# A change to a kernel

A Trainium2 kernel in raw Bass. Each change is traced through the code before it is run; then its result is given, and at the end why.

## The inputs

From the reference program:

~~~python
D_MODEL = 1024
BATCH = 1
SEQ = 1024
DEPTH = 1
CONV_WIDTH = D_MODEL // 2
RWKV_WIDTH = D_MODEL - CONV_WIDTH
RWKV_HEAD = 64
RWKV_HEADS = RWKV_WIDTH // RWKV_HEAD
CONV_K = 31
DECAY_LORA = 64
A_LORA = 64
GATE_LORA = 160
D_FF = 2816
FFN_CONV_K = 3
N_RWKV_IN = 3 * RWKV_WIDTH + DECAY_LORA + A_LORA + GATE_LORA
N_IN = 2 * CONV_WIDTH + N_RWKV_IN
RWKV_SPLITS = (RWKV_WIDTH, 2 * RWKV_WIDTH, 3 * RWKV_WIDTH,
               3 * RWKV_WIDTH + DECAY_LORA, 3 * RWKV_WIDTH + DECAY_LORA + A_LORA)
RMS_EPS = 1e-6
LN_EPS = 1e-5
LNX_EPS = 64e-5
DEPTH_2 = 2
HEAD_DIM = 64
ATTN_WIDTH = D_MODEL
N_Q_HEADS = ATTN_WIDTH // HEAD_DIM
N_KV_HEADS = N_Q_HEADS // 4
Q_PER_KV = N_Q_HEADS // N_KV_HEADS
KV_WIDTH = N_KV_HEADS * HEAD_DIM
WINDOW = 128
ATTN_BLOCK = 128
D_INNER = D_MODEL
SSM_HEAD_DIM = 64
N_SSM_HEADS = D_INNER // SSM_HEAD_DIM
N_SSM_GROUPS = 2
SSM_HEADS_PER_GROUP = N_SSM_HEADS // N_SSM_GROUPS
D_STATE = 128
CONV_WIDTH_2 = 4
CHUNK = 128
RMS_EPS_2 = 1e-5
def setup_inputs(seed=0):
    out = dict(first_inputs(seed))
    for name, value in second_inputs(seed + 1).items():
        if name != "x":
            out[name + "_2"] = value
    return out
def setup_inputs(seed=0):
    import zlib
    import numpy as np
    out = dict(_drawn_inputs(seed))
    spreads = {}
    factors = {'mix_post_g': 3.131,
     'conv_dw_b': 6.601,
     'conv_ln_g': 3.947,
     'conv_ln_b': 8.0,
     'w2': 4.409,
     'k_k': 4.347,
     'k_a': 3.777,
     'lnx_g': 5.781,
     'lnx_b': 8.0,
     'ffn_pre_g': 2.762,
     'ffn_post_g': 3.897,
     'ffn_dw_b': 6.919,
     'conv_b_2': 5.768,
     'd_skip_2': 2.752,
     'ssm_norm_w_2': 8.0,
     'sinks_2': 5.386}
    for name, (base, spread) in spreads.items():
        noise = np.random.default_rng([zlib.crc32(name.encode()), seed]).standard_normal(out[name].shape)
        drawn = base * np.exp(spread * noise) if base else spread * noise
        out[name] = __import__('jax').numpy.asarray(drawn.astype(out[name].dtype))
    for name, factor in factors.items():
        out[name] = (out[name] * factor).astype(out[name].dtype)
    return out
~~~

## The kernel

This version passes the check below. Parts that the changes do not touch are left out, as marked.

~~~python
from collections import namedtuple
from contextlib import ExitStack
import numpy as np
import concourse.bass as bass
from concourse import mybir
F32 = mybir.dt.float32
F32R = mybir.dt.float32r
ACT = mybir.ActivationFunctionType
ALU = mybir.AluOpType
AX = mybir.AxisListType.X
P = 128
T = 1024
D = 1024
TT = T // P
KT = D // P
NH = T // 2
# ... lines 17 to 20 left out
HD = 64
# ... lines 22 to 26 left out
D_FF = 2816
FT = D_FF // P
RMS_EPS, LN_EPS, LNX_EPS, RMS_EPS_2 = 1e-6, 1e-5, 64e-5, 1e-5
DECAY = float(np.exp(-0.5))
LAYERS = 2
QH, KVH = 16, 4
KVW = KVH * HD
DI = 1024
SH = DI // HD
# ... lines 36 to 39 left out
XT = XBC // P
# ... lines 41 to 65 left out
def shape_constants():
# ... lines 67 to 69 left out
    parts = {
# ... lines 71 to 85 left out
def alloc(m, ctx, name, shape, dtype=F32):
    m.tensors += 1
    return ctx.enter_context(m.nc.sbuf_tensor(f"{name}_sb{m.tensors}", shape, dtype))
# ... lines 89 to 94 left out
        self.ctx = ExitStack()
        self.tensors = 0
        self.phases = 0
        self.used = []
# ... lines 99 to 101 left out
    m.PS = m.ctx.enter_context(nc.psum_tensor("PS", [P, 8, 512], F32))
# ... lines 103 to 119 left out
def phase(m, names):
    m.phases += 1
    handles = [m.nc.alloc_semaphore(f"{n}_{m.phases}") for n in names.split()]
    m.used += handles
    return namedtuple("Signals", names)(*handles)
def recycle(m):
    m.nc.clear_and_free_semaphores(m.used)
    m.used = []
# ... lines 128 to 131 left out
        self.m, self.s, self.sub, self.slots, self.bank, self.row = m, s, sub, slots, bank, row
# ... lines 133 to 171 left out
    def __init__(self, m, src, norm, HH, HL, X, ev, ada_room=None):
        self.m, self.src, self.norm, self.HH, self.HL = m, src, norm, HH, HL
        self.X, self.ev = X, ev.rearrange("p (a b) -> p a b", a=2)
        self.s = s = phase(m, self.signals + (self.ada_signals if ada_room else ""))
        self.x_in = [s.in0, s.in1, s.in2, s.in3, s.in4, s.in5, s.in6, s.in7]
        self.ada = AdaRows(m, s, norm, ada_room[:-1], KT - 1, ada_room[-1]) if ada_room else None
        self.rstd, self.eps = m.small[:, TT:2 * TT], m.small[:, 2 * TT:2 * TT + 1]
# ... lines 179 to 184 left out
    def sync(self, sp, first_weights=None):
# ... lines 186 to 276 left out
def half_product(m, pe, WH, WL, HH, HL, bank, half, ready=None):
# ... lines 278 to 284 left out
def in_projection(m, MIX, RKQ, V, LO, WA, G2, HH, HL, h):
    nc, t, PS = m.nc, m.t, m.PS
    with ExitStack() as ctx:
        RAW = alloc(m, ctx, "w_raw", [P, 2, KT, P])
        WH = alloc(m, ctx, "w_high", [P, 2, KT, P], F32R)
        WL = alloc(m, ctx, "w_low", [P, 2, KT, P], F32R)
# ... lines 291 to 293 left out
        raw_in = [s.raw0, s.raw1]
# ... lines 295 to 300 left out
        N = len(jobs)
# ... lines 302 to 381 left out
        def _(dve):
# ... lines 383 to 398 left out
            for n, (kind, i) in enumerate(jobs):
# ... lines 400 to 408 left out
                elif kind in ("rkv", "lora"):
                    at = i if kind == "rkv" else 12 + i
                    r = rows((kind, i))
                    dst = rkv(i)[:, 1:T] if kind == "rkv" else LO[0:r, i, 1:T]
# ... lines 413 to 420 left out
def mixing_operands(m, MIX, RKQ, LO, WA, GM, G2, A, CS, PC, bonus, LB):
    nc, t, PS = m.nc, m.t, m.PS
    QW = 2 * P
    SLOTS = 3
    with ExitStack() as ctx:
# ... lines 426 to 430 left out
        SLOT = alloc(m, ctx, "ada_slots", [P, SLOTS, 2 * D])
# ... lines 432 to 442 left out
        eps = m.small[:, 0:1]
        both = m.small[:, 32:32 + 2 * KT]
        rows = lambda g: slice(32 * g, 32 * g + 32)
        part = lambda g: slice(QW * g, QW * (g + 1))
# ... lines 447 to 450 left out
        def _(sp):
            def load(j):
                k = j % KT
                if j < KT:
                    src, dst = t.ada_w[k * P:(k + 1) * P, 3 * D:5 * D], SLOT[:, j % SLOTS]
                else:
                    src = t.ada_w[k * P:(k + 1) * P].rearrange("p (a n) -> p a n", n=D)[:, 2:6:3]
                    dst = SLOT[:, j % SLOTS].rearrange("p (a n) -> p a n", a=2)
# ... lines 459 to 636 left out
        def _(dve):
            v = nc.vector
            def first(q):
# ... lines 640 to 712 left out
def rwkv_recurrence(m, RKQ, V, A, PC, LO, G2, bonus, MIX, LB):
    nc, t, PS = m.nc, m.t, m.PS
    with ExitStack() as ctx:
# ... lines 716 to 723 left out
        S = alloc(m, ctx, "state", [P, 3, CT, HD])
# ... lines 725 to 742 left out
        steps = [("PB", 2, "dve", 1.2), ("N", 2, "dve", 0.6), ("TRa", 2, "act", 1.8), ("SQ1a", 1, "dve", 1.0),
# ... lines 744 to 752 left out
        for k in range(TT + 2):
            at, g, used = k * whole / 2, k % 2, {b: -1 for b in range(4)}
# ... lines 755 to 771 left out
        count, filled, emptied, before, last_in, done = {"act": 0, "dve": 0}, {}, {}, {}, {}, 0
# ... lines 773 to 797 left out
        def _(pe):
# ... lines 799 to 806 left out
            for k, g, name, eng, banks in plan:
# ... lines 808 to 816 left out
                if name in ("TRa", "TRb"):
                    if name == "TRa" and k >= 2:
                        pe.wait_ge(s.bonus, k - 1)
                    for i in range(2):
                        for f in range(CT):
                            src = ((V[:, f], A[:, f]) if name == "TRa" else
# ... lines 823 to 1036 left out
        def _(dve):
# ... lines 1038 to 1059 left out
            after = {"AP1": y_variance, "AP2": y_normed, "F2": y_gated}
# ... lines 1061 to 1109 left out
def out_projection(m, tiles, w, GM, X, dst):
    nc, t, PS = m.nc, m.t, m.PS
    with ExitStack() as ctx:
        WH = alloc(m, ctx, "wo_high", [P, KT, D], F32R)
        WL = alloc(m, ctx, "wo_low", [P, KT, D], F32R)
        RAW = alloc(m, ctx, "wo_raw", [P, 2, D])
# ... lines 1116 to 1120 left out
        raw_in = [s.raw0, s.raw1]
        block = ctx.enter_context(nc.Block())
        ss, rstd, eps = m.small[:, 0:TT], m.small[:, TT:2 * TT], m.small[:, 2 * TT:2 * TT + 1]
# ... lines 1124 to 1138 left out
        def _(pe):
# ... lines 1140 to 1145 left out
            for q in range(KT):
                pe.wait_ge(s.low, q + 1)
                pe.wait_ge(s.wlow, q + 1)
                for k in range(G):
                    for half in range(2):
                        last = product(k, q, half)
                    if q == KT - 1:
                        last.then_inc(s.prod, 1)
                if q < KT - 1:
                    last.then_inc(s.used, 1)
            pe.wait_ge(s.prod, G)
            pe.sem_inc(s.used, 1)
            for k in range(G, TT):
                pe.wait_ge(s.ps_free, k - G + 1)
                for q in range(KT):
                    if k == G:
                        pe.wait_ge(s.low, KT + q + 1)
                    for half in range(2):
                        last = product(k, q, half)
                last.then_inc(s.prod, 1)
        @block.scalar
        def _(act):
            def part(n):
                g, q = n // KT, n % KT
                if g:
                    act.wait_ge(s.used, q + 1)
                if q >= CT and not g:
                    i = q - CT
                    nc.scalar.activation(tiles[q], tiles[q], ACT.Silu, scale=m.col("conv_ln_g", i),
                                         bias=m.col("conv_ln_b", i)).then_inc(s.gate, 1)
                    act.wait_ge(s.gate, i + 1)
                nc.scalar.copy(TH[:, q], tiles[q][:, g * NH:(g + 1) * NH]).then_inc(s.high, 1)
            for q in range(KT):
                act.wait_ge(raw_in[q % 2], 16 * (q // 2 + 1))
                nc.scalar.copy(WH[:, q], RAW[:, q % 2]).then_inc(s.whigh, 1)
                part(q)
            act.wait_ge(s.eps, 1)
            for q in range(KT):
                part(KT + q)
            for k in range(TT):
                act.wait_ge(s.prod, k + 1)
# ... lines 1187 to 1189 left out
                nc.scalar.activation(rstd[:, k:k + 1], ss[:, k:k + 1], ACT.Sqrt, scale=1.0 / D, bias=eps
                                     ).then_inc(s.rooted, 1)
        @block.vector
        def _(dve):
            v = nc.vector
            def rest(n):
                g, q = n // KT, n % KT
                if g:
                    dve.wait_ge(s.used, q + 1)
                dve.wait_ge(s.high, n + 1)
                v.tensor_tensor(TL[:, q], tiles[q][:, g * NH:(g + 1) * NH], TH[:, q], ALU.subtract).then_inc(s.low, 1)
            v.memset(eps, RMS_EPS).then_inc(s.eps, 1)
            for q in range(KT):
                dve.wait_ge(s.whigh, q + 1)
                v.tensor_tensor(WL[:, q], RAW[:, q % 2], WH[:, q], ALU.subtract).then_inc(s.wlow, 1)
                rest(q)
            for q in range(KT):
                rest(KT + q)
            dve.wait_ge(s.x_in, 16)
            for k in range(TT):
                dve.wait_ge(s.rooted, k + 1)
                v.reciprocal(rstd[:, k:k + 1], rstd[:, k:k + 1]).then_inc(s.done, 1)
                dve.wait_ge(s.done, 2 * k + 1)
                v.scalar_tensor_tensor(out=tmp[:, k % 2], in0=bank2(m, k % G), scalar=rstd[:, k:k + 1],
# ... lines 1214 to 1220 stand in the diff
        WH = alloc(m, ctx, "up_high", [P, 2, KT, P], F32R)
        WL = alloc(m, ctx, "up_low", [P, 2, KT, P], F32R)
        Z = alloc(m, ctx, "z", [P, 2, T])
        s = phase(m, "raw0 raw1 raw_free ready high split tile_done ps_free tap2 chain silu mid")
        raw_in = [s.raw0, s.raw1]
        block = ctx.enter_context(nc.Block())
        col = lambda name, at: m.cols[:, bass.ds(at + COLS[name][0], 1)]
        @block.sync
        def _(sp):
            h.sync(sp)
            sp.sem_inc(s.raw_free, 2)
            with sp.Fori(0, FT // 2) as i:
                at = [[sp.snap(i * 2 * P + j * P + c * D_FF) for c in range(2)] for j in range(2)]
                for j in range(2):
                    for c in range(2):
# ... lines 1236 to 1241 stand in the diff
            with pool.Fori(0, FT // 2) as i:
                for j in range(2):
                    for c in range(2):
                        pool.wait_ge(raw_in[c], i * 32 + 16 * j + 16)
                        pool.wait_ge(s.tile_done, i * 4 + 2 * j + c + 1)
                        pool.sem_inc(s.ready, 1)
                        nc.gpsimd.tensor_copy(WH[:, c], RAW[:, c]).then_inc(s.high, 1)
                        pool.wait_ge(s.high, i * 4 + 2 * j + c + 1)
# ... lines 1250 to 1255 stand in the diff
            h.tensor(pe, 1)
            pe.wait_ge(h.s.low, KT)
            pe.wait_ge(h.s.low_dve, KT)
            pe.sem_inc(s.tile_done, 2)
            with pe.Fori(0, FT // 2) as i:
                for j in range(2):
                    for c in range(2):
                        n = 2 * j + c
                        pe.wait_ge(s.split, i * 4 + n + 1)
                        pe.wait_ge(s.ps_free, i * 4 + n + 1)
                        half_product(m, pe, WH[:, c], WL[:, c], HH, HL, 2 * n, 0)
                        half_product(m, pe, WH[:, c], WL[:, c], HH, HL, 2 * n + 1, 1).then_inc(s.tile_done, 1)
        @block.scalar
        def _(act):
            h.scalar(act)
            with act.Fori(0, FT // 2) as i:
                for j in range(2):
                    act.wait_ge(s.mid, i * 2 + j + 1)
                    for c in range(2):
                        ch = i * 2 + (j + c * FT)
                        act.wait_ge(s.tile_done, i * 4 + 2 * j + c + 1 + 2)
                        nc.scalar.activation(Z[:, c], bank2(m, 2 * j + c), ACT.Identity,
                                             scale=col("ffn_w", i * 6 + (j + c * FT) * 3 + 2), bias=col("ffn_b", ch)
# ... lines 1279 to 1282 left out
        def _(dve):
# ... lines 1284 to 1287 left out
            with dve.Fori(0, FT // 2) as i:
                for j in range(2):
                    for c in range(2):
                        n = 2 * j + c
                        dve.wait_ge(s.tap2, i * 4 + n + 1)
                        for tap in (1, 2):
                            z = Z[:, c, tap:T]
                            ins = v.scalar_tensor_tensor(out=z, in0=bank2(m, n)[:, 0:T - tap],
                                                         scalar=col("ffn_w", i * 6 + (j + c * FT) * 3 + 2 - tap),
                                                         in1=z, op0=ALU.mult, op1=ALU.add)
                            if tap == 1:
                                ins.then_inc(s.chain, 1)
                                dve.wait_ge(s.chain, i * 4 + n + 1)
                        ins.then_inc(s.ps_free, 1)
                    dve.wait_ge(s.silu, i * 2 + j + 1)
# ... lines 1303 to 1322 stand in the diff
        steps = [(half, q) for half in range(2) for q in range(FT)]
# ... lines 1324 to 1361 stand in the diff
                        pe.wait_ge(s.moved, k + 1)
                    last = product(i, k)
                    if i == FT - 1:
                        last.then_inc(s.prod, 1)
                if i != FT - 1:
                    last.then_inc(s.used, 1)
# ... lines 1368 to 1374 stand in the diff
                    last = product(i, k)
                last.then_inc(s.prod, 1)
        @block.scalar
        def _(act):
            def high(i):
                if i >= SLOTS:
                    act.wait_ge(s.used, i - SLOTS + 1)
                nc.scalar.copy(MH[:, i % SLOTS], MID[:, steps[i][1]]).then_inc(s.high, 1)
            for i in range(FT):
                high(i)
            for k in range(TT):
                act.wait_ge(s.prod, k + 1)
                nc.scalar.copy(F[:, k], PS[:, k, :]).then_inc(s.moved, 1)
                if k % 2:
                    high(FT + k // 2)
            for i in range(FT + TT // 2, 2 * FT):
                high(i)
            act.wait_ge(s.eps, 1)
            act.wait_ge(s.moved, TT)
            act.wait_ge(s.low, 2 * FT)
            junk = MID[:, TT, 0:NH]
            for k in range(TT):
                if k:
                    act.wait_ge(s.sq, k)
                nc.scalar.activation(junk, F[:, k], ACT.Square, accum_out=ss[:, k:k + 1]).then_inc(s.sq, 1)
            act.wait_ge(s.sq, TT)
            nc.scalar.activation(base[:, 0:TT], ss[:, 0:TT], ACT.Identity, scale=1.0 / D, bias=eps).then_inc(s.based, 1)
            act.wait_ge(s.based, 1)
            for k in range(TT):
                act.wait_ge(s.prod, TT + k + 1)
                act.wait_ge(s.sq, TT + k)
                nc.scalar.activation(junk, PS[:, k, :], ACT.Square, accum_out=ss[:, TT + k:TT + k + 1]
                                     ).then_inc(s.sq, 1)
                act.wait_ge(s.sq, TT + k + 1)
                nc.scalar.activation(rstd[:, k:k + 1], ss[:, TT + k:TT + k + 1], ACT.Sqrt, scale=1.0 / D,
                                     bias=base[:, k:k + 1]).then_inc(s.rooted, 1)
        @block.vector
        def _(dve):
            v = nc.vector
            v.memset(eps, RMS_EPS).then_inc(s.eps, 1)
            for i, (half, q) in enumerate(steps):
                dve.wait_ge(s.high, i + 1)
                v.tensor_tensor(ML[:, i % SLOTS], MID[:, q], MH[:, i % SLOTS], ALU.subtract).then_inc(s.low, 1)
            dve.wait_ge(s.x_in, 16)
            dve.wait_ge(s.moved, TT)
            dve.wait_ge(s.sq, TT)
            for k in range(TT):
                scaled = MID[:, TT + 1 + k % 2]
                dve.wait_ge(s.rooted, k + 1)
                v.reciprocal(rstd[:, k:k + 1], rstd[:, k:k + 1]).then_inc(s.inverse, 1)
                dve.wait_ge(s.inverse, k + 1)
                v.scalar_tensor_tensor(out=scaled[:, NH:D], in0=PS[:, k, :], scalar=rstd[:, k:k + 1],
                                       in1=GM[:, NH:D], op0=ALU.mult, op1=ALU.mult)
                v.scalar_tensor_tensor(out=scaled[:, 0:NH], in0=F[:, k], scalar=rstd[:, k:k + 1], in1=GM[:, 0:NH],
                                       op0=ALU.mult, op1=ALU.mult).then_inc(s.scaled, 1)
                dve.wait_ge(s.scaled, k + 1)
                v.tensor_tensor(X[:, k], X[:, k], scaled, ALU.add).then_inc(s.out, 1)
class Ahead:
    def __init__(self, m, raw, layer, w, at):
        self.raw = raw
        self.src = w[:, at:at + P].rearrange("(k p) n -> p k n", p=P)
        self.ahead_in = m.nc.alloc_semaphore(f"ahead_in_{layer}")
    def load(self, sp):
        sp.dma_start(self.raw, self.src).then_inc(self.ahead_in, 16)
# ... lines 1439 to 1446 left out
class TurnedIn:
    def __init__(self, m, HH, HL):
        self.m, self.HH, self.HL = m, HH, HL
# ... lines 1450 to 1464 left out
    def scalar(self, act):
        for n in range(2 * KT):
            act.wait_ge(self.s.turned, n + 1)
            self.m.nc.scalar.copy(self.HH[self.at(n)], self.m.PS[:, n % 4, :]).then_inc(self.s.high, 1)
    def vector(self, dve):
        for n in range(2 * KT):
            dve.wait_ge(self.s.high, n + 1)
            self.m.nc.vector.tensor_tensor(self.HL[self.at(n)], self.m.PS[:, n % 4, :], self.HH[self.at(n)],
                                           ALU.subtract).then_inc(self.s.low, 1)
class StepSizes:
    def __init__(self, m, ctx, dt_bias, a_log, DT, NA, EI, DE, CD, DA, rows_d):
        self.m, self.dt_bias, self.a_log, self.rows_d = m, dt_bias, a_log, rows_d
        self.DT, self.NA, self.EI, self.DE, self.CD, self.DA = DT, NA, EI, DE, CD, DA
# ... lines 1478 to 1484 left out
    def scalar_raw(self, act):
# ... lines 1486 to 1489 left out
        nc.scalar.activation(self.tmp[:, 0], self.DT[:], ACT.Abs).then_inc(s.e, 1)
        act.wait_ge(s.e, 2)
        nc.scalar.activation(self.tmp[:, 1], self.tmp[:, 0], ACT.Exp, scale=-1.0).then_inc(s.e, 1)
    def scalar_sums(self, act):
        s, nc = self.s, self.m.nc
        act.wait_ge(s.sums, 1)
        nc.scalar.activation(self.EI[:], self.sums, ACT.Exp).then_inc(s.ex, 1)
        nc.scalar.mul(self.NA[:], self.sums, -1.0).then_inc(s.acs, 1)
    def scalar_ends(self, act):
        s, nc = self.s, self.m.nc
        act.wait_ge(s.last, 1)
        nc.scalar.activation(self.CD[:], self.ends, ACT.Exp).then_inc(s.ex, 1)
# ... lines 1502 to 1507 left out
    def vector(self, dve):
        s, v = self.s, self.m.nc.vector
        do = Chain(dve, s.chain)
        ax, e, sv, z, poly = (self.tmp[:, i] for i in range(5))
        by_head = lambda ap: ap.rearrange("p (c h) -> p c h", h=SH)
        every = lambda row: row.unsqueeze(1).to_broadcast([P, TT, SH])
        dve.wait_ge(s.par_in, 32)
        v.tensor_tensor(by_head(self.DT[:]), by_head(self.DT[:]), every(self.rows[:, 0]), ALU.add).then_inc(s.ab, 1)
# ... lines 1516 to 1525 left out
        do(v.scalar_tensor_tensor(out=self.DT[:], in0=self.DT[:], scalar=0.0, in1=poly, op0=ALU.max, op1=ALU.add))
        do(v.scalar_tensor_tensor(out=by_head(self.DA[:]), in0=by_head(self.DT[:]), scalar=-1.0,
                                  in1=every(self.rows[:, 1]), op0=ALU.mult, op1=ALU.mult))
        dve.wait_ge(s.acs, 1)
        dve.wait_ge(s.last, 1)
        dve.wait_ge(s.ex, 2)
        v.tensor_tensor(self.DE[:], self.ends, self.NA[:], ALU.add).then_inc(s.ex, 1)
    def tensor_sums(self, pe):
        pe.wait_ge(self.s.chain, 5 + 2 * 7 + 3)
        pe.matmul(self.sums, self.m.const("tri"), self.DA[:], start=True, stop=True).then_inc(self.s.sums, 1)
    def tensor_ends(self, pe):
# ... lines 1537 to 1543 stand in the diff
        KH = land.YS
        V = alloc(m, ctx, "v", [P, TT, KVW])
        RAW = land.XB[:].rearrange("p a k n -> p (a k n)").rearrange("p (s k n) -> p s k n", s=3, k=KT)
        WH = alloc(m, ctx, "w_high", [P, 2, KT, P], F32R)
        WL = alloc(m, ctx, "w_low", [P, 2, KT, P], F32R)
        ST = alloc(m, ctx, "staged", [P, 2, T])
        BIAS = land.AA[:].rearrange("p a (g b) n -> p a g (b n)", g=G4)
        SC = alloc(m, ctx, "scores", [P, 2, G4, 2 * P])
        PT = alloc(m, ctx, "probs_turned", [P, 2, 2, G4 * P])
        SK = alloc(m, ctx, "sinks", [P, QH])
# ... lines 1554 to 1557 left out
        s = phase(m, "raw0 raw1 raw2 split wchain tile act_free dve_free tap silu stage0 stage1 bias0 bias1 sink_in "
                     "swapped scored biased neg exps rden chain probs turned moved0 moved1 outed gated "
                     "stored small small_free")
        raw_in, stage, bias_in = [s.raw0, s.raw1, s.raw2], [s.stage0, s.stage1], [s.bias0, s.bias1]
        block = ctx.enter_context(nc.Block())
        units = [(g, nb) for g in range(KVH) for nb in range(TT)]
        N = len(units)
        lo = lambda nb: P if nb == 0 else 0
        first = [("k", 0), ("k", 1), ("v", 0), ("v", 1), ("dt", 0), ("q", 0), ("q", 1), ("za", 0), ("za", 1)]
        rest = [("xbc", i) for i in range(XT)] + [("zs", i) for i in range(KT)]
        beside = []
        for g in range(KVH):
            ahead = [] if g == KVH - 1 else [("q", 2 * g + 2), ("q", 2 * g + 3), ("za", 2 * g + 2), ("za", 2 * g + 3)]
# ... lines 1571 to 1577 left out
        slot = {job: j % 2 for j, job in enumerate(staged)}
        before = {job: sum(o[0] in ("xbc", "zs") for o in staged[:j] if slot[o] == slot[job])
                  for j, job in enumerate(staged)}
# ... lines 1581 to 1589 left out
        def _(sp):
            step.sync(sp)
            sp.dma_start(SK[:], sinks.to_broadcast([P, QH])).then_inc(s.sink_in, 16)
            for n, (kind, i) in enumerate(jobs):
                if n >= 3:
                    sp.wait_ge(s.split, n - 2)
                at = column[kind] + i * P
                if n:
                    sp.dma_start(RAW[:, n % 3], w[:, at:at + P].rearrange("(k p) n -> p k n", p=P)
                                 ).then_inc(raw_in[n % 3], 16)
# ... lines 1600 to 1608 left out
            def first_weights(i):
                at = 2 * i * P
                sp.dma_start(land.pieces[:, 2 * i:2 * i + 2], w_out[at:at + 2 * P, 0:NH].rearrange("(q p) n -> p q n", p=P)
                             ).then_inc(land.first_in[i], 16)
# ... lines 1613 to 1720 left out
        def _(pool):
            def split(n):
                raw = RAW[:, n % 3] if n else primed.raw
                if n:
                    pool.wait_ge(raw_in[n % 3], 16 * (n // 3 + (n % 3 > 0)))
                else:
                    pool.wait_ge(primed.ahead_in, 16)
                if n >= 2:
                    pool.wait_ge(s.tile, n - 1)
                nc.gpsimd.tensor_copy(WH[:, n % 2], raw).then_inc(s.wchain, 1)
                pool.wait_ge(s.wchain, n + 1)
                nc.gpsimd.tensor_tensor(WL[:, n % 2], raw, WH[:, n % 2], ALU.subtract).then_inc(s.split, 1)
# ... lines 1733 to 1743 left out
        def _(act):
            def store(job):
                dst = (xbc_d if job[0] == "xbc" else gate_d)[job[1]]
                act.dma_start(dst, ST[:, slot[job]]).then_inc(stage[slot[job]], 16)
            def store_attention(g):
                act.wait_ge(s.gated, TT * (g + 1))
                act.dma_start(attn_d[2 * g:2 * g + 2].rearrange("k p t -> p k t"),
                              AT[:, 2 * (g % 2):2 * (g % 2) + 2]).then_inc(s.stored, 16)
            def store_last_attention(part):
                g, at = KVH - 1, slice(part * NH, (part + 1) * NH)
                act.wait_ge(s.gated, TT * g + (part + 1) * TT // 2)
                act.dma_start(attn_d[2 * g:2 * g + 2, :, at].rearrange("k p t -> p k t"),
                              AT[:, 2 * (g % 2):2 * (g % 2) + 2, at]).then_inc(
                                  (land.half_stored, land.rest_stored)[part], 16)
            silus = [0]
            def evacuate(n):
                kind, i = jobs[n]
                act.wait_ge(s.tile, n + 1)
                src = bank2(m, pair(n))
                if kind in ("v", "dt", "xbc", "zs"):
                    st = ST[:, slot[kind, i]]
                    if before[kind, i]:
# ... lines 1766 to 1771 stand in the diff
                    g = i // 2
                    if g >= 2:
                        act.wait_ge(s.scored, TT * (g - 1))
                    nc.scalar.copy(QT[:, i % 4], src).then_inc(s.act_free, 1)
                elif kind == "za":
                    g = i // 2
                    if g >= 2:
                        act.wait_ge(s.stored, 16 * (g - 1))
                    nc.scalar.activation(AT[:, i % 4], src, ACT.Silu).then_inc(s.act_free, 1)
                elif kind in ("v", "dt"):
                    nc.scalar.copy(st, src).then_inc(s.act_free, 1)
                elif kind == "zs":
                    nc.scalar.activation(st, src, ACT.Silu).then_inc(s.act_free, 1)
                    act.wait_ge(s.act_free, act_jobs.index((kind, i)) + 1)
                    store((kind, i))
                else:
                    ch = layer * XT + i
                    nc.scalar.activation(st, src, ACT.Identity, bias=m.col("conv_b_2", ch),
                                         scale=m.col("conv_w_2", ch * CK2 + CK2 - 1)).then_inc(s.tap, 1)
            def finish(n):
                job = jobs[n]
                if job[0] == "xbc":
                    act.wait_ge(s.dve_free, dve_jobs.index(job) + 1)
                    nc.scalar.activation(ST[:, slot[job]], ST[:, slot[job]], ACT.Silu).then_inc(s.silu, 1)
# ... lines 1796 to 1843 left out
            act.wait_ge(step.s.row_out, 16)
        @block.vector
        def _(dve):
# ... lines 1847 to 1870 left out
            def inverse(u):
# ... lines 1872 to 1874 left out
            def taps(n):
                kind, i = jobs[n]
                if kind != "xbc":
                    return
                dve.wait_ge(s.tap, dve_jobs.index((kind, i)) + 1)
# ... lines 1880 to 1887 left out
            def gate(u):
# ... lines 1889 to 1897 left out
            step.vector(dve)
            dve.wait_ge(s.sink_in, 16)
            for u in range(N + 1):
                if u < N:
                    bias(u)
                if u:
                    move1(u - 1)
                if u < N:
                    inverse(u)
                if u:
                    taps(F + u - 1)
                    gate(u - 1)
# ... lines 1910 to 1916 stand in the diff
    UNITS, FREE = 4 * TT, 2 * TT + 2
    with ExitStack() as ctx:
        XB, AA, YS, raw = land.XB, land.AA, land.YS, land.pieces
        RS = alloc(m, ctx, "inverse_rms", [P, 2, HD])
        ZS = alloc(m, ctx, "z_gate", [P, KT, P])
        YT = alloc(m, ctx, "y_turned", [P, 2, KT, P])
        E = alloc(m, ctx, "decays", [P, SLOTS, SH, P])
# ... lines 1924 to 1931 left out
        WH = alloc(m, ctx, "w_high", [P, WS, NH], F32R)
        RAW = alloc(m, ctx, "w_raw", [P, 4, NH])
        WL = alloc(m, ctx, "w_low", [P, WS, NH], F32R)
        skip, skip_col = skip[:, 0], skip[:, 1, 0:KT]
        Y, S = YS[:, 0:2], YS[:, 2:4]
# ... lines 1937 to 1939 left out
        eps, ln_eps = m.small[:, 40:41], m.small[:, 41:42]
        s = phase(m, "skip_in row_in0 row_in1 row_in2 z_in x_in0 x_in1 x_in2 raw0 raw1 raw2 raw3 "
                     "b x yo st yd ss spread er_in rates kept cb moved small skipped joined xdt xde yo_out st_out y gate grown floored exps masked "
                     "squared rooted inverse normed y_out0 y_out1 high low prod added "
                     "wfirst whigh wchain wsplit piece ln_in centre root chain out stored")
        row_in, xb_in, aa_in, first_in = [s.row_in0, s.row_in1, s.row_in2], land.xb_in, land.aa_in, land.first_in
        x_in, raw_in, y_out = [s.x_in0, s.x_in1, s.x_in2], [s.raw0, s.raw1, s.raw2, s.raw3], [s.y_out0, s.y_out1]
# ... lines 1947 to 1953 left out
        before = lambda u: u - 1 if u < FREE else u - 3
        def unit(u):
            part, k = u // TT, u % TT
            return part // 2, part % 2, k
        def slot_empty(eng, i):
            j, q = (i - WS) // KT, (i - WS) % KT
            if q == KT - 1:
                eng.wait_ge(s.prod, TT * (j + 1))
# ... lines 1962 to 1966 left out
        part = lambda h: slice(h % 2 * HD, (h % 2 + 1) * HD)
# ... lines 1968 to 1970 left out
        def _(sp):
            def rows(c):
                sp.dma_start(E[:, c % SLOTS], rows_d[c * SH:(c + 1) * SH].unsqueeze(0).to_broadcast([P, SH, P])
                             ).then_inc(row_in[c % SLOTS], 16)
            def rate_rows(c):
# ... lines 1976 to 1978 left out
                for a in range(2):
                    sp.dma_start(ER[part(a)], pairs[a:a + 1].to_broadcast([HD, KT, P])).then_inc(s.er_in, 16)
            def inputs(c):
                sp.dma_start(XB[:, c % 2], chunk(xbc_d[:, :, cols(c)])).then_inc(xb_in[c % 2], 16)
            def gates(c):
                if c:
                    sp.wait_ge(s.gate, c)
                sp.dma_start(ZS[:], chunk(gate_d[:, :, cols(c)])).then_inc(s.z_in, 16)
            def residual(i):
                a, b = RESIDUAL[i:i + 2]
                sp.dma_start(X[:, a:b], src[a * P:b * P].rearrange("(k p) n -> p k n", p=P)).then_inc(x_in[i], 16)
            def piece_of(i):
                part, q = i // KT, i % KT
                row, half = part // 2 * KT + q, part % 2
                return w[row * P:(row + 1) * P, half * NH:(half + 1) * NH]
            def weights(i):
                if i >= KT + 4:
                    sp.wait_ge(s.wsplit, i - KT - 3)
                sp.dma_start(RAW[:, i % 4], piece_of(i)).then_inc(raw_in[i % 4], 16)
# ... lines 1998 to 2003 stand in the diff
            rows(1)
            residual(1)
            rate_rows(1)
            for signal, count in gates_stored:
                sp.wait_ge(signal, count)
            for i in range(KT, KT + 4):
                weights(i)
            rows(2)
            gates(0)
            sp.wait_ge(land.rest_stored, 16)
            residual(2)
            for c in range(TT):
# ... lines 2016 to 2028 left out
                for i in {0: range(KT + 4, WS + 4), 2: range(WS + 4, WS + KT + 4),
                          6: range(WS + KT + 4, WS + 2 * KT + 4)}.get(c, ()):
                    weights(i)
            store(TT - 1)
            sp.dma_start(LN[:, 0], ln_g.to_broadcast([P, D])).then_inc(s.ln_in, 16)
            sp.dma_start(LN[:, 1], ln_b.to_broadcast([P, D])).then_inc(s.ln_in, 16)
            if ahead:
                ahead.load(sp)
            for i in range(WS + 2 * KT + 4, 4 * KT):
# ... lines 2038 to 2045 stand in the diff
            def fill(n):
                for _ in range(n):
                    u, q = pieces.pop(0)
                    k = u % TT
                    i = u // TT * KT + q
                    if q == 0:
                        pe.wait_ge(s.low, u + 1)
# ... lines 2053 to 2059 left out
                    for a, b in ((AH, WH), (AH, WL), (AL, WH)):
                        last = pe.matmul(PS[:, bank(u), :], a[:, u % 2, q], b[:, i % WS],
                                         start=q == 0 and a is AH and b is WH, stop=q == KT - 1 and a is AL)
                    if q == KT - 1:
                        last.then_inc(s.prod, 1)
                    elif k == TT - 1:
                        last.then_inc(s.piece, 1)
            def b_and_cb(c):
                pe.wait_ge(xb_in[c % 2], 16 * (c // 2 + 1))
                if c:
                    pe.wait_ge(s.moved, c)
# ... lines 2071 to 2090 left out
            def to_state(c):
                pe.wait_ge(s.moved, c + 1)
# ... lines 2093 to 2157 left out
        def _(pool):
            def split(i):
# ... lines 2160 to 2195 left out
        def _(act):
# ... lines 2197 to 2206 left out
            def high(u):
# ... lines 2208 to 2213 left out
            def first(i):
# ... lines 2215 to 2299 left out
        def _(dve):
            v = nc.vector
            def low(u):
# ... lines 2303 to 2316 left out
            def first(i):
# ... lines 2318 to 2355 left out
            def gate(c):
# ... lines 2357 to 2392 left out
            for c in range(TT):
# ... lines 2394 to 2402 left out
                if c < TT - 1:
                    dve.wait_ge(s.st, c + 1)
                    after = S[:, (c + 1) % 2]
# ... lines 2406 to 2409 left out
                    else:
                        dve.wait_ge(s.wfirst, KT)
                        v.tensor_copy(after, PS[:, X_ST, :].rearrange("p a b -> p (a b)")).then_inc(s.st_out, 1)
# ... lines 2413 to 2428 left out
                low(a + 2)
# ... lines 2430 to 2433 left out
                gate(c)
            add(FREE - 1)
            low(FREE + 1)
            add(FREE)
            invert(TT - 1)
            low(FREE + 2)
            add(FREE + 1)
            normalise(TT - 1)
            for u in range(FREE + 2, UNITS):
                if u + 1 < UNITS:
                    low(u + 1)
                add(u)
                k = u - (UNITS - TT)
                if k >= 0:
                    centre(k)
# ... lines 2449 to 2455 stand in the diff
        with ExitStack() as mixing:
            MIX = alloc(m, mixing, "mix", [P, CT, T])
            V = alloc(m, mixing, "values", [P, CT, T])
            with ExitStack() as operands:
                WA = on_the_right(m, operands, "lora_w", [P, CW])
                G2 = on_the_right(m, operands, "g2", [P, 2, CW])
                LO = alloc(m, operands, "lora", [P, 3, T])
                RKQ = alloc(m, operands, "rkq", [P, 3 * CT, T])
                with ExitStack() as parts:
                    HH = alloc(m, parts, "h_high", [P, KT, T], F32R)
                    with ExitStack() as early:
                        ADA = alloc(m, early, "ada_rows", [P, KT, T])
                    HL = alloc(m, parts, "h_low", [P, KT, T], F32R)
                    slots = [flat(at[:, 2 * i:2 * i + 2]) for at, n in ((MIX, 2), (RKQ[:, 2 * CT:3 * CT], 2), (ADA, 4))
                             for i in range(n)]
                    h = NormedIn(m, t.x, 0, HH, HL, RKQ[:, 0:TT], V[:, 0], slots + [V[:, 1, 0:512]])
                    in_projection(m, MIX, RKQ, V, LO, WA, G2, HH, HL, h)
                m.HT = alloc(m, operands, "HT", [P, KT, T])
                with ExitStack() as inner:
                    LB = alloc(m, inner, "ln_wide", [P, T])
                    PC = alloc(m, inner, "chunk_decay", [P, CT, T // CH])
                    bonus = alloc(m, inner, "bonus", [P, TT * RH])
                    mixing_operands(m, MIX, RKQ, LO, WA, GM, G2, m.HT[:, 0:CT], m.HT[:, CT:2 * CT], PC,
                                    bonus, LB)
                    rwkv_recurrence(m, RKQ, V, m.HT[:, 0:CT], PC, LO, G2, bonus, MIX, LB)
            tiles = [V[:, q] for q in range(CT)] + [MIX[:, q] for q in range(CT)]
            out_projection(m, tiles, t.w_out, GM[0], alloc(m, mixing, "x_tokens", [P, TT, D]), x_mid)
        recycle(m)
        with ExitStack() as ctx:
# ... lines 2485 to 2493 stand in the diff
    attn_d, xbc_d, gate_d = scratch("attn", KT), scratch("xbc", XT), scratch("gate", KT)
    y_d = scratch("state_out", KT)
    rows_d = m.nc.dram_tensor(f"running_sums_{i}", (TT * SH, P), F32, kind="Internal").ap()
    with ExitStack() as whole:
        DT, DA, NA, EI, DE, CD = (alloc(m, whole, n, [P, TT * SH]) for n in ("dt", "dta", "na", "ei", "de", "cd"))
        XB = alloc(m, whole, "xbc", [P, 2, XT, P])
        AA = alloc(m, whole, "attn_raw", [P, 2, KT, P])
        YS = alloc(m, whole, "y_and_state", [P, 4, DI])
        with ExitStack() as ctx:
            HH, HL = (alloc(m, ctx, n, [P, KT, T], F32R) for n in ("x_high", "x_low"))
            land = Landing(m, XB, AA, YS)
# ... lines 2505 to 2525 stand in the diff
    a = {k: _np.ascontiguousarray(v) for k, v in inputs.items()}
    column = lambda v: v.reshape(-1, P).T
    taps = lambda w: _np.transpose(w.reshape(w.shape[0], -1, P), (2, 1, 0)).reshape(P, -1)
    mu = _np.zeros((15 * P,), a["rwkv_mu"].dtype)
    mu[:a["rwkv_mu"].shape[1]] = a["rwkv_mu"][0]
    ada = a["ada_b"][0].reshape(6, D)
    parts = {
# ... lines 2533 to 2538 left out
        "conv_b_2": _np.concatenate([column(a["conv_b_2"][i]) for i in range(LAYERS)], axis=1),
        "norm_w_2": _np.concatenate([column(a["ssm_norm_w_2"][i]) for i in range(LAYERS)], axis=1),
        "conv_w_2": _np.concatenate([taps(a["conv_w_2"][i]) for i in range(LAYERS)], axis=1),
    }
    consts, alibi = shape_constants()
    arrays = {
        "cols": _np.ascontiguousarray(_np.concatenate([parts[n] for n in COLS], axis=1)),
        "consts": consts, "alibi": alibi, "x": a["x"][0],
    }
    for name in ("ada_w", "w_in", "w_out", "w_up", "w_down", "w2", "a2", "g2"):
# ... lines 2549 to 2572 left out
~~~

## The check

Each version is built for the chip and then run in the instruction-level simulator with its race detector on. The run must end, and the outputs must be finite and agree with the reference within bounds. A version can fail by a data race, a semaphore race, a deadlock, NaN or inf, wrong values, a read of memory that it has not written, or a refusal by the build. The simulator fills memory that was never written with NaN and refuses most reads of bytes that still belong to an earlier tile.

## Change 1, to the kernel above

~~~diff
--- before.py
+++ after.py
@@ -1214,7 +1214,7 @@
                                        in1=GM, op0=ALU.mult, op1=ALU.mult).then_inc(s.ps_free, 1)
                 dve.wait_ge(s.ps_free, k + 1)
                 v.tensor_tensor(X[:, k], X[:, k], tmp[:, k % 2], ALU.add).then_inc(s.done, 1)
-def up_projection(m, MID, HH, HL, h):
+def up_projection(m, MID, HH, HL, h, first_raw, first_loaded, first_split):
     nc, t, PS = m.nc, m.t, m.PS
     with ExitStack() as ctx:
         RAW = alloc(m, ctx, "up_raw", [P, 2, KT, P])
@@ -1236,6 +1236,8 @@
                         sp.wait_ge(s.raw_free, i * 4 + 2 * j + c + 1)
                         sp.dma_start(RAW[:, c], t.w_up[:, bass.ds(at[j][c], P)].rearrange("(k p) n -> p k n", p=P)
                                      ).then_inc(raw_in[c], 16)
+            for q in range(2):
+                sp.dma_start(first_raw[:, q], t.w_down[q * P:(q + 1) * P, 0:NH]).then_inc(first_loaded[q], 16)
         @block.gpsimd
         def _(pool):
             h.gpsimd(pool, range(2 * KT))
@@ -1250,6 +1252,12 @@
                         nc.gpsimd.tensor_tensor(WL[:, c], RAW[:, c], WH[:, c], ALU.subtract).then_inc(s.split, 1)
                         pool.wait_ge(s.split, i * 4 + 2 * j + c + 1)
                         pool.sem_inc(s.raw_free, 1)
+            for q in range(2):
+                high, low = (RAW[:, q].rearrange("p (a b) n -> p a (b n)", a=2)[:, a] for a in range(2))
+                pool.wait_ge(first_loaded[q], 16)
+                nc.gpsimd.tensor_copy(high.bitcast(F32R), first_raw[:, q]).then_inc(s.high, 1)
+                pool.wait_ge(s.high, 2 * FT + q + 1)
+                nc.gpsimd.tensor_tensor(low.bitcast(F32R), first_raw[:, q], high.bitcast(F32R), ALU.subtract).then_inc(first_split, 1)
         @block.tensor
         def _(pe):
             h.tensor(pe, 0)
@@ -1303,20 +1311,17 @@
                     dve.wait_ge(s.ps_free, i * 4 + 2 * j + 2 + 4)
                     v.tensor_tensor(MID[:, bass.ds(i * 2 + j, 1), :].rearrange("p a b -> p (a b)"), Z[:, 0],
                                     Z[:, 1], ALU.mult).then_inc(s.mid, 1)
-def down_projection(m, MID, GM, src, dst, ahead):
+def down_projection(m, MID, GM, src, dst, ahead, dst_stored, RAW, raw_in, split):
     nc, t, PS = m.nc, m.t, m.PS
     SLOTS, LAST = 5, 4
     with ExitStack() as ctx:
         F = alloc(m, ctx, "f", [P, TT, NH])
         MH = alloc(m, ctx, "mid_high", [P, SLOTS, T], F32R)
         ML = alloc(m, ctx, "mid_low", [P, SLOTS, T], F32R)
-        RAW = alloc(m, ctx, "down_raw", [P, 2, NH])
-        WH = alloc(m, ctx, "down_high", [P, SLOTS, NH], F32R)
-        WL = alloc(m, ctx, "down_low", [P, SLOTS, NH], F32R)
+        W = alloc(m, ctx, "down_parts", [P, SLOTS, 2, NH], F32R)
+        WH, WL = (lambda i: W[:, (i + 2) % SLOTS, 0]), (lambda i: W[:, (i + 2) % SLOTS, 1])
         X = MID[:, 0:TT]
-        s = phase(m, "raw0 raw1 x_in high low whigh split used prod moved eps sq based rooted inverse scaled chain out "
-                     "stored")
-        raw_in = [s.raw0, s.raw1]
+        s = phase(m, "x_in high low whigh used prod moved eps sq based rooted inverse scaled chain out")
         block = ctx.enter_context(nc.Block())
         ss, base, rstd, eps = (m.small[:, 2 * i * TT:2 * (i + 1) * TT] for i in range(4))
         eps = eps[:, 0:1]
@@ -1324,38 +1329,38 @@
         @block.sync
         def _(sp):
             for i, (half, q) in enumerate(steps):
-                if i >= 2:
-                    sp.wait_ge(s.split, i - 1)
+                if i < 2:
+                    continue
+                sp.wait_ge(split, i - 1)
                 sp.dma_start(RAW[:, i % 2], t.w_down[q * P:(q + 1) * P, half * NH:(half + 1) * NH]
                              ).then_inc(raw_in[i % 2], 16)
                 if i == FT + TT + 2:
                     sp.wait_ge(s.low, FT + TT)
                     sp.dma_start(X, src.rearrange("(k p) n -> p k n", p=P)).then_inc(s.x_in, 16)
+            sp.wait_ge(split, 2 * FT)
             ahead.load(sp)
             for k in range(TT):
                 sp.wait_ge(s.out, k + 1)
-                sp.dma_start(dst[k * P:(k + 1) * P], X[:, k]).then_inc(s.stored, 16)
-            sp.wait_ge(s.stored, 16 * TT)
+                sp.dma_start(dst[k * P:(k + 1) * P], X[:, k]).then_inc(dst_stored, 16)
         @block.gpsimd
         def _(pool):
-            for i in range(len(steps)):
+            for i in range(2, len(steps)):
                 pool.wait_ge(raw_in[i % 2], 16 * (i // 2 + 1))
                 if i >= SLOTS:
                     pool.wait_ge(s.used, i - SLOTS + 1)
-                nc.gpsimd.tensor_copy(WH[:, i % SLOTS], RAW[:, i % 2]).then_inc(s.whigh, 1)
-                pool.wait_ge(s.whigh, i + 1)
-                nc.gpsimd.tensor_tensor(WL[:, i % SLOTS], RAW[:, i % 2], WH[:, i % SLOTS], ALU.subtract
-                                        ).then_inc(s.split, 1)
+                nc.gpsimd.tensor_copy(WH(i), RAW[:, i % 2]).then_inc(s.whigh, 1)
+                pool.wait_ge(s.whigh, i - 1)
+                nc.gpsimd.tensor_tensor(WL(i), RAW[:, i % 2], WH(i), ALU.subtract).then_inc(split, 1)
         @block.tensor
         def _(pe):
             def product(i, k):
                 half, q = steps[i]
                 for a, b in ((MH, WH), (MH, WL), (ML, WH)):
-                    last = pe.matmul(PS[:, k, :], a[:, i % SLOTS, k * P:(k + 1) * P], b[:, i % SLOTS],
+                    last = pe.matmul(PS[:, k, :], a[:, i % SLOTS, k * P:(k + 1) * P], b(i),
                                      start=q == 0 and a is MH and b is WH, stop=q == FT - 1 and a is ML)
                 return last
             for i in range(2 * FT - LAST):
-                pe.wait_ge(s.split, i + 1)
+                pe.wait_ge(split, i + 1)
                 pe.wait_ge(s.low, i + 1)
                 for k in range(TT):
                     if i == FT:
@@ -1368,7 +1373,7 @@
                 else:
                     pe.wait_ge(s.prod, TT)
                     pe.sem_inc(s.used, 1)
-            pe.wait_ge(s.split, 2 * FT)
+            pe.wait_ge(split, 2 * FT)
             pe.wait_ge(s.low, 2 * FT)
             for k in range(TT):
                 for i in range(2 * FT - LAST, 2 * FT):
@@ -1537,7 +1542,7 @@
         pe.wait_ge(self.s.acs, 1)
         pe.matmul(self.ends, self.m.const("minus_last"), self.NA[:], start=True, stop=True).then_inc(self.s.last, 1)
         pe.transpose(self.m.PS[:, 3, 0:TT * SH], self.NA[:], self.m.const("ident")).then_inc(self.s.turned, 1)
-def projections_and_attention(m, layer, w, sinks, HH, HL, x, step, attn_d, xbc_d, gate_d, primed, land, w_out):
+def projections_and_attention(m, layer, w, sinks, HH, HL, x, step, attn_d, xbc_d, gate_d, primed, land, w_out, src_stored):
     nc, t, PS = m.nc, m.t, m.PS
     G4 = 4
     with ExitStack() as ctx:
@@ -1766,6 +1771,8 @@
                         act.wait_ge(stage[slot[kind, i]], 16 * before[kind, i])
                     elif kind in ("dt", "xbc", "zs"):
                         act.wait_ge(s.small, 1 if kind == "dt" else 2)
+                elif kind == "q" and i == 0:
+                    act.wait_ge(src_stored, 16 * TT)
                 if kind == "k":
                     nc.scalar.copy(KH[:, i], src).then_inc(s.act_free, 1)
                 elif kind == "q":
@@ -1910,7 +1917,7 @@
     gates_stored = [(stage[i], 16 * sum(slot[j] == i for j in staged if j[0] in ("xbc", "zs"))) for i in range(2)]
     return gates_stored
 def state_space_and_mix(m, layer, d_skip, xbc_d, gate_d, rows_d, attn_d, y_d, src, w, ln_g, ln_b, dst, ahead,
-                        DT, A, NA, EI, DE, CD, land, gates_stored):
+                        DT, A, NA, EI, DE, CD, land, gates_stored, src_stored, dst_stored):
     nc, t, PS, X = m.nc, m.t, m.PS, m.HT
     GW = DI // SG
     SLOTS, WS = 3, 9
@@ -1998,6 +2005,7 @@
             def store(c):
                 sp.wait_ge(s.normed, c + 1)
                 sp.dma_start(chunk(y_d[:, :, cols(c)]), YT[:, c % 2]).then_inc(y_out[c % 2], 16)
+            sp.wait_ge(src_stored, 16 * TT)
             rows(0)
             sp.dma_start(skip, d_skip.to_broadcast([P, SH])).then_inc(s.skip_in, 16)
             residual(0)
@@ -2038,8 +2046,9 @@
                 weights(i)
             for k in range(TT):
                 sp.wait_ge(s.out, k + 1)
-                sp.dma_start(dst[k * P:(k + 1) * P], X[:, k]).then_inc(s.stored, 16)
-            sp.wait_ge(s.stored, 16 * TT)
+                sp.dma_start(dst[k * P:(k + 1) * P], X[:, k]).then_inc(dst_stored or s.stored, 16)
+            if not dst_stored:
+                sp.wait_ge(s.stored, 16 * TT)
         @block.tensor
         def _(pe):
             pieces = [(u, q) for u in range(UNITS) for q in range(KT)]
@@ -2449,7 +2458,7 @@
                     if k:
                         finish(k - 1)
             finish(TT - 1)
-def first_block(m, gate, x_mid, dst, ahead):
+def first_block(m, gate, x_mid, dst, ahead, dst_stored):
     nc, t = m.nc, m.t
     with ExitStack() as whole:
         GM = [gate, on_the_right(m, whole, "gate", [P, D])[:]]
@@ -2485,9 +2494,13 @@
             MID = alloc(m, ctx, "mid", [P, FT, T])
             with ExitStack() as parts:
                 HH, HL = (alloc(m, parts, n, [P, KT, T], F32R) for n in ("h_high", "h_low"))
-                up_projection(m, MID, HH, HL, NormedIn(m, x_mid, 1, HH, HL, MID[:, 0:TT], MID[:, TT]))
-            down_projection(m, MID, GM[1], x_mid, dst, ahead)
-def second_layer(m, i, src, dst, primed, after):
+                first = phase(m, "raw0 raw1 split")
+                first_loaded = [first.raw0, first.raw1]
+                first_raw = gate.rearrange("p (a n) -> p a n", a=2)
+                up_projection(m, MID, HH, HL, NormedIn(m, x_mid, 1, HH, HL, MID[:, 0:TT], MID[:, TT]), first_raw,
+                              first_loaded, first.split)
+            down_projection(m, MID, GM[1], x_mid, dst, ahead, dst_stored, first_raw, first_loaded, first.split)
+def second_layer(m, i, src, dst, primed, after, src_stored, dst_stored):
     t = m.t
     row = lambda ap: ap[i:i + 1]
     scratch = lambda name, tiles: m.nc.dram_tensor(f"{name}_{i}", (tiles, P, T), F32, kind="Internal").ap()
@@ -2505,21 +2518,22 @@
             x = TurnedIn(m, HH, HL)
             step = StepSizes(m, ctx, row(t.dt_bias_2), row(t.a_log_2), DT, NA, EI, DE, CD, DA, rows_d)
             gates_stored = projections_and_attention(m, i, t.w_in_2[i], row(t.sinks_2), HH, HL, x, step, attn_d, xbc_d,
-                                                     gate_d, primed, land, t.w_out_2[i])
+                                                     gate_d, primed, land, t.w_out_2[i], src_stored)
         state_space_and_mix(m, i, row(t.d_skip_2), xbc_d, gate_d, rows_d, attn_d, y_d, src, t.w_out_2[i], row(t.ln_g_2),
-                            row(t.ln_b_2), dst, after, DT, DA, NA, EI, DE, CD, land, gates_stored)
+                            row(t.ln_b_2), dst, after, DT, DA, NA, EI, DE, CD, land, gates_stored, src_stored, dst_stored)
 def hybrid_kernel(nc, t):
     m = make(nc, t)
     between = lambda name: nc.dram_tensor(name, (T, D), F32, kind="Internal").ap()
     x_mid, x1, x2 = between("after_mixing"), between("after_first_block"), between("after_first_layer")
     shared = on_the_right(m, m.ctx, "gate_or_weights", [P, D])[:]
     weights = [Ahead(m, shared.rearrange("p (k n) -> p k n", k=KT), i, t.w_in_2[i], O_K) for i in range(LAYERS)]
-    first_block(m, shared, x_mid, x1, weights[0])
+    rows_stored = [nc.alloc_semaphore(f"rows_stored_{i}") for i in range(LAYERS)]
+    first_block(m, shared, x_mid, x1, weights[0], rows_stored[0])
     m.HT = alloc(m, m.ctx, "HT_2", [P, KT, T])
     recycle(m)
-    second_layer(m, 0, x1, x2, weights[0], weights[1])
+    second_layer(m, 0, x1, x2, weights[0], weights[1], rows_stored[0], rows_stored[1])
     recycle(m)
-    second_layer(m, 1, x2, t.out, weights[1], None)
+    second_layer(m, 1, x2, t.out, weights[1], None, rows_stored[1], None)
     m.ctx.close()
 def laid_out(inputs):
     import numpy as _np
~~~

### Trace

Step 1, hunks in order.
- `up_projection` gains `first_raw`, `first_loaded`, `first_split`.
- Its sync queue gains two DMAs of `w_down` tiles 0 and 1 into `first_raw[:, q]`.
- Its gpsimd queue gains two copy/subtract pairs writing the halves of `RAW[:, q]`.
- `down_projection` takes `RAW`, `raw_in`, `split`, `dst_stored` from outside. One tensor `W` [P, 5, 2, 512] replaces `WH`/`WL`, indexed at `(i + 2) % SLOTS`. Steps 0 and 1 are no longer loaded or split there, `ahead.load` waits for `split`, and the final wait for the stores goes.
- `projections_and_attention` gains a wait on `src_stored` before evacuating `("q", 0)`.
- `state_space_and_mix` waits on `src_stored` first, and stores on `dst_stored` without a final wait in layer 0.
- `first_block`, `second_layer`, `hybrid_kernel` pass these along. `gate` doubles as `first_raw`, and `rows_stored` adds two semaphores outside `m.used`.

Step 2, where do parts 0 and 1 land? No line in `down_projection` writes `WH(0)` or `WH(1)`, so the bytes written in `up_projection` must be the same bytes. After `MID`, `up_projection` runs above `HH` and `HL`: each 8*1024*4 = 32768 bytes, together 65536. `RAW` is its first allocation, so it covers 65536 to 73728 past the end of `MID`. In `down_projection`, `parts` is closed. `F` is 8*512*4 = 16384, `MH` 5*1024*4 = 20480, `ML` 20480, so `W` starts at 57344. A slot is 2*512*4 = 4096. Step 0 uses slot 2, at 57344 + 8192 = 65536. Step 1 uses slot 3, at 69632. `RAW[:, 1]` starts at 65536 + 4096 = 69632. Both match exactly.

Step 3, the halves. `RAW[:, q]` is [P, 8, 128]. Rearranged with a=2 it is [P, 2, 512], contiguous. Half 0 is high and half 1 is low, as in `W[:, slot, 0]` and `W[:, slot, 1]`. The writes carry `bitcast(F32R)`, so the values are produced in the dtype the matmul reads. Operands are SBUF with 512 elements each, legal for GpSimd.

Step 4, could reading under another name be refused? The printed kernel carries X this way: `X = MID[:, 0:TT]` is written at the end of `down_projection`, and then `HT_2` is allocated over the start of `MID`. `TurnedIn(m, HH, HL)` receives no source, so `m.HT` appears to be what it reads; its read lines are left out. Physically the bytes of `W` slots 2 and 3 are written and nothing printed touches them in between: in `down_projection` the first gpsimd writes are i=2 to slot 4, i=3 to slot 0, i=4 to slot 1. i=5 goes to slot 2 after `used >= 1`, which step 0 raises.

Step 5, is `RAW` free when gpsimd overwrites it? FT // 2 = 11 trips give 44 tiles. At i=10, j=1, c=1 the queue waits `split >= 44`, so its own reads are complete, including those of `RAW[:, 0]`. Every load into `RAW` was awaited through `raw_in[c]`. The tensor engine reads `WH`/`WL` only. Then `s.high` goes to 45 and 46, and the waits are `2 * FT + q + 1` = 45, 46. The subtract reading `high` is thus ordered even across the Q7 cores.

Step 6, is `gate` free for `first_raw`? `GM[0]` is `gate`, used by `out_projection`, an earlier block. `down_projection` uses `GM[1]`, a separate tensor. `NormedIn` for `x_mid` gets no `ada_room` and no gate. The other user is `Ahead`, whose `raw` is the same `shared`. Its load now follows `sp.wait_ge(split, 2 * FT)`. Increments: 2 in the first block plus 42 for i=2..43, total 44. That is exact, and the last increment is on the last reader of `RAW`.

Step 7, counts in `down_projection`. Sync i=2 waits `split >= 1`, then loads `RAW[:, 0]`, bringing `raw_in[0]` to 32. Gpsimd i=2 waits 16*(1+1) = 32. i=3 waits `split >= 2` and 32 on the other. Middle, i=22: sync waits split 21, gpsimd waits raw 192, and twelve loads on semaphore 0 (two of 0, 2, ... 22) give 192. i=43: sync waits 42, gpsimd waits 352, which is 22 loads. `whigh` is waited at i - 1: first 1, last 42, with 42 copies. Each semaphore has at most one DMA in flight, because the reload waits for the split.

Step 8, tensor engine. `pe.wait_ge(split, i + 1)` for i=0 is met by the first-block subtract, whose high part was completed before it. `b is WH` still holds on the lambda, so `start` is set only for q=0 with MH and WH. `used` reaches 40 and gpsimd needs at most 39. No cycle appears.

Step 9, names. The new `phase` string omits raw0, raw1, split, stored; every printed use of those in `down_projection` is replaced. `first` provides raw0, raw1, split, and is recycled only after every increment has been awaited. `rows_stored` is not in `m.used`, so no clear meets its pending increments.

Step 10, what did the removed wait protect? It covered `x1` in DRAM and the X bytes being read by the stores. `x1` is read by `residual`, now behind `sp.wait_ge(src_stored, 16 * TT)` = 128, the full sum of eight DMAs. As the Trainium skill's DMA page states, only the full total shows that all data landed, and that total is used. The X bytes equal `HT_2`, and new tensors of the second layer are allocated beyond it. In the attention block `QT` and `AT` may lie in `m.HT`; their definition is left out. The order in `first` is k, k, v, v, dt, q, and the wait sits before q 0 on the activation queue. `za` writes come later on that same queue. k goes to `KH = land.YS`, v and dt to `ST`, none of which is `HT_2`.

Step 11, layer 0 into layer 1. `dst_stored` is `rows_stored[1]`, with eight stores, and layer 1 waits 128 at both places. For the last layer `dst_stored` is None, so `s.stored` and its wait remain. The new `elif kind == "q"` attaches to the outer `if`, so k and za skip it.

Step 12, space falls: `W` is 20480 bytes against 24576 before. Semaphores grow by a couple at most; no total can be formed.

Step 13, weighing. No fault was found. The riskiest new access is the tensor engine's read of `WH(0)` and `WL(0)` in bytes written as `RAW[:, 0]`. It is closed by `(i + 2) % SLOTS` meeting offset 65536 and by `pe.wait_ge(split, i + 1)`. The remaining doubt is an unseen write to `m.HT` before q 0. The forecast is that it passes.

Verdict before the run: it passes the check (chance of passing: 86 in 100).

### Result

The version read memory that it had not written, or went out of bounds.

~~~text
RuntimeError: Attempt to read data for sbuf tensor down_parts_sb61 (id: 66) accessed memory that's potentially conflicting with
  - up_raw_sb54 (line 88, 
~~~

## Trying a fix

The message, cut after "line 88,", refuses a read through `down_parts_sb61` because its bytes still belong to `up_raw_sb54`; line 88 is the `alloc` return. Change 1 writes parts 0 and 1 through `RAW` in `up_projection`, 65536 to 73728 bytes past `MID`. `W` starts at 57344, so its slots 2 and 3 cover those bytes, and `product(0, k)` reads `WH(0)` through a tensor that never wrote them. The setting lines are `W = alloc(...)` and its `(i + 2) % SLOTS`. Equal addresses do not carry ownership. A repair can use one tensor, live in both functions, for each part. The upper functions' `WH` and `WL` can be it: already F32R, four slots each, without extra space. The write must then await `tile_done`.

~~~diff
--- before.py
+++ after.py
@@ -1215,10 +1215,8 @@
                 dve.wait_ge(s.ps_free, k + 1)
                 v.tensor_tensor(X[:, k], X[:, k], tmp[:, k % 2], ALU.add).then_inc(s.done, 1)
-def up_projection(m, MID, HH, HL, h, first_raw, first_loaded, first_split):
+def up_projection(m, MID, HH, HL, h, first_raw, first_loaded, first_split, WH, WL):
     nc, t, PS = m.nc, m.t, m.PS
     with ExitStack() as ctx:
         RAW = alloc(m, ctx, "up_raw", [P, 2, KT, P])
-        WH = alloc(m, ctx, "up_high", [P, 2, KT, P], F32R)
-        WL = alloc(m, ctx, "up_low", [P, 2, KT, P], F32R)
         Z = alloc(m, ctx, "z", [P, 2, T])
         s = phase(m, "raw0 raw1 raw_free ready high split tile_done ps_free tap2 chain silu mid")
@@ -1253,10 +1251,11 @@
                         pool.wait_ge(s.split, i * 4 + 2 * j + c + 1)
                         pool.sem_inc(s.raw_free, 1)
+            pool.wait_ge(s.tile_done, 2 * FT + 2)
             for q in range(2):
-                high, low = (RAW[:, q].rearrange("p (a b) n -> p a (b n)", a=2)[:, a] for a in range(2))
+                high, low = (at[:, 0, q * KT // 2:(q + 1) * KT // 2].rearrange("p k n -> p (k n)") for at in (WH, WL))
                 pool.wait_ge(first_loaded[q], 16)
-                nc.gpsimd.tensor_copy(high.bitcast(F32R), first_raw[:, q]).then_inc(s.high, 1)
+                nc.gpsimd.tensor_copy(high, first_raw[:, q]).then_inc(s.high, 1)
                 pool.wait_ge(s.high, 2 * FT + q + 1)
-                nc.gpsimd.tensor_tensor(low.bitcast(F32R), first_raw[:, q], high.bitcast(F32R), ALU.subtract).then_inc(first_split, 1)
+                nc.gpsimd.tensor_tensor(low, first_raw[:, q], high, ALU.subtract).then_inc(first_split, 1)
         @block.tensor
         def _(pe):
@@ -1312,5 +1311,5 @@
                     v.tensor_tensor(MID[:, bass.ds(i * 2 + j, 1), :].rearrange("p a b -> p (a b)"), Z[:, 0],
                                     Z[:, 1], ALU.mult).then_inc(s.mid, 1)
-def down_projection(m, MID, GM, src, dst, ahead, dst_stored, RAW, raw_in, split):
+def down_projection(m, MID, GM, src, dst, ahead, dst_stored, RAW, raw_in, split, highs, lows):
     nc, t, PS = m.nc, m.t, m.PS
     SLOTS, LAST = 5, 4
@@ -1319,6 +1318,9 @@
         MH = alloc(m, ctx, "mid_high", [P, SLOTS, T], F32R)
         ML = alloc(m, ctx, "mid_low", [P, SLOTS, T], F32R)
-        W = alloc(m, ctx, "down_parts", [P, SLOTS, 2, NH], F32R)
-        WH, WL = (lambda i: W[:, (i + 2) % SLOTS, 0]), (lambda i: W[:, (i + 2) % SLOTS, 1])
+        W = alloc(m, ctx, "down_parts", [P, 2, NH], F32R)
+        def parts_of(shared, at):
+            slots = shared[:].rearrange("p c k n -> p (c k n)").rearrange("p (s n) -> p s n", n=NH)
+            return lambda i: slots[:, i % SLOTS] if i % SLOTS < SLOTS - 1 else W[:, at]
+        WH, WL = parts_of(highs, 0), parts_of(lows, 1)
         X = MID[:, 0:TT]
         s = phase(m, "x_in high low whigh used prod moved eps sq based rooted inverse scaled chain out")
@@ -2493,4 +2495,5 @@
         with ExitStack() as ctx:
             MID = alloc(m, ctx, "mid", [P, FT, T])
+            highs, lows = (alloc(m, ctx, n, [P, 2, KT, P], F32R) for n in ("ffn_high", "ffn_low"))
             with ExitStack() as parts:
                 HH, HL = (alloc(m, parts, n, [P, KT, T], F32R) for n in ("h_high", "h_low"))
@@ -2499,6 +2502,7 @@
                 first_raw = gate.rearrange("p (a n) -> p a n", a=2)
                 up_projection(m, MID, HH, HL, NormedIn(m, x_mid, 1, HH, HL, MID[:, 0:TT], MID[:, TT]), first_raw,
-                              first_loaded, first.split)
-            down_projection(m, MID, GM[1], x_mid, dst, ahead, dst_stored, first_raw, first_loaded, first.split)
+                              first_loaded, first.split, highs, lows)
+            down_projection(m, MID, GM[1], x_mid, dst, ahead, dst_stored, first_raw, first_loaded, first.split,
+                            highs, lows)
 def second_layer(m, i, src, dst, primed, after, src_stored, dst_stored):
     t = m.t
~~~

Parts 0 and 1 are now written and read through the same two tensors, so no name changes hands. `tile_done` ends at 2 + 44 = 46, which the new wait asks for, and by then every matmul reading them is complete. Space stays level: 16384 bytes are shared, and slot 4 adds 4096, which makes the same 20480. The main remaining risk is a fault that this refusal hid, such as the unawaited row stores reading `MID` while `HT_2` takes its place. Chance of passing: 80 in 100.

The patched version passed the check.

The pass confirms that writing and reading parts 0 and 1 through the same tensors cures the ownership fault, though this version was not run on a chip. The wait for 46 asks one tile more than needed, as 45 covers `WH[:, 0]` and `WL[:, 0]`. The split can no longer overlap the last tiles' matmuls.

## Why change 1 failed

The deciding rule comes from the stated check: most reads are refused while their bytes still belong to an earlier tile. Before the change, `down_projection` split i=0 and i=1 itself, into the `WH` and `WL` that its matmuls read, so each part had one owner.

By the printed arithmetic a chip would find the intended bytes, ordered by `split`, so only the checker objects. This was not run on a chip.

The trace in hindsight. Step 4 asked the right question, "could reading under another name be refused?", and closed it wrongly. It leaned on `X = MID[:, 0:TT]` and `HT_2`, although it noted that the read lines of `TurnedIn` are left out, and then on "Physically the bytes of `W` slots 2 and 3 are written". The check speaks of ownership, not of physical content. The printed lines do not show how the read of `HT_2` meets that rule, so it could not serve as a precedent.

Steps 2 to 4 held all that was needed: the matching offsets and the first writes under `W` at i=2. Set beside the sentence on bytes that belong to an earlier tile, they gave the failure. Step 13 even named the read of `WH(0)` as the riskiest and closed it by address and semaphore, neither of which changes the owner. The patched version changes the owner and adds the wait on `tile_done` that the new place needs.

The semaphore counts of steps 5, 7 and 8 and the sizes of step 12 recount correctly.

To carry over. When a change hands data from one SBUF allocation to a later one at the same address, check that every byte is written under the name it is read by: this checker refuses most reads of bytes that still belong to an earlier tile, and for those matching offsets and semaphores do not satisfy its ownership rule.
